# A change to a kernel

A Trainium2 kernel in raw Bass. Each change is traced through the code before it is run; then its result is given, and at the end why.

## The inputs

From the reference program:

~~~python
D_MODEL = 1024
BATCH = 1
SEQ = 512
DEPTH = 2
N_MIXERS = 2
N_RET_LAYERS = (DEPTH + 1) // 2
N_CONV_LAYERS = DEPTH // 2
RET_HEADS = 4
RET_DK = 256
RET_DV = 512
RET_QK = RET_HEADS * RET_DK
RET_V = RET_HEADS * RET_DV
RET_IN = 2 * RET_QK + 2 * RET_V
RET_CHUNK = 128
ROPE_BASE = 10000.0
CONV_WIDTH = 31
MOE_GROUPS = 4
MOE_EXPERTS_PER_GROUP = 8
MOE_EXPERTS = MOE_GROUPS * MOE_EXPERTS_PER_GROUP
MOE_TOPK = 2
MOE_FF = 512
MOE_BLOCK = 128
NORM_EPS = 1e-6
kernel_name = "hybrid_retention_conformer_hmoe"
_drawn_inputs = setup_inputs
def setup_inputs(seed: int = 0) -> dict:
    key = jax.random.key(seed)
    ks = iter(jax.random.split(key, 32))
    D = D_MODEL
    f32 = jnp.float32
    def nrm(shape, scale):
        return jax.random.normal(next(ks), shape, f32) * scale
    x = jax.random.normal(next(ks), (BATCH, SEQ, D), f32)
    offs = jax.random.randint(next(ks), (BATCH, 1), 0, 1024, dtype=jnp.int32)
    positions = (jnp.arange(SEQ, dtype=jnp.int32)[None, :] + offs).astype(jnp.int32)
    return {
        "x": x,
        "positions": positions,
        "norm_mix_g": 1.0 + nrm((DEPTH, D), 0.01),
        "norm_ffn_g": 1.0 + nrm((DEPTH, D), 0.01),
        "ret_w_in": nrm((N_RET_LAYERS, D, RET_IN), D ** -0.5),
        "ret_head_g": 1.0 + nrm((N_RET_LAYERS, RET_V), 0.01),
        "ret_w_out": nrm((N_RET_LAYERS, RET_V, D), RET_V ** -0.5),
        "conv_w_pw1": nrm((N_CONV_LAYERS, D, 2 * D), D ** -0.5),
        "conv_b_pw1": nrm((N_CONV_LAYERS, 2 * D), 0.01),
        "conv_w_dw": nrm((N_CONV_LAYERS, CONV_WIDTH, D), CONV_WIDTH ** -0.5),
        "conv_b_dw": nrm((N_CONV_LAYERS, D), 0.01),
        "conv_ln_g": 1.0 + nrm((N_CONV_LAYERS, D), 0.01),
        "conv_ln_b": nrm((N_CONV_LAYERS, D), 0.01),
        "conv_w_pw2": nrm((N_CONV_LAYERS, D, D), D ** -0.5),
        "conv_b_pw2": nrm((N_CONV_LAYERS, D), 0.01),
        "moe_w_rg": nrm((DEPTH, D, MOE_GROUPS), D ** -0.5),
        "moe_b_rg": nrm((DEPTH, MOE_GROUPS), 0.01),
        "moe_w_re": nrm((DEPTH, D, MOE_EXPERTS), D ** -0.5),
        "moe_b_re": nrm((DEPTH, MOE_EXPERTS), 0.01),
        "moe_w_gate": nrm((DEPTH, MOE_EXPERTS, D, MOE_FF), D ** -0.5),
        "moe_w_up": nrm((DEPTH, MOE_EXPERTS, D, MOE_FF), D ** -0.5),
        "moe_w_down": nrm((DEPTH, MOE_EXPERTS, MOE_FF, D), MOE_FF ** -0.5),
        "final_norm_g": 1.0 + nrm((D,), 0.01),
    }
def setup_inputs(seed=0):
    import zlib
    import numpy as np
    out = dict(_drawn_inputs(seed))
    spreads = {}
    factors = {'ret_head_g': 12.794,
     'conv_b_pw1': 3.908,
     'conv_b_dw': 3.539,
     'conv_ln_g': 33.315,
     'conv_ln_b': 32.31,
     'conv_b_pw2': 21.432,
     'moe_b_rg': 15.118,
     'final_norm_g': 32.057,
     'norm_ffn_g': 5.572,
     'moe_b_re': 4.593}
    for name, (base, spread) in spreads.items():
        noise = np.random.default_rng([zlib.crc32(name.encode()), seed]).standard_normal(out[name].shape)
        drawn = base * np.exp(spread * noise) if base else spread * noise
        out[name] = jnp.asarray(drawn.astype(out[name].dtype))
    for name, factor in factors.items():
        out[name] = (out[name] * factor).astype(out[name].dtype)
    return out
~~~

## The kernel

This version passes the check below. Parts that the changes do not touch are left out, as marked.

~~~python
from contextlib import ExitStack
import numpy as np
import concourse.bass as bass
from concourse import mybir
ALU = mybir.AluOpType
ACT = mybir.ActivationFunctionType
F32 = mybir.dt.float32
F32R = mybir.dt.float32r
I32 = mybir.dt.int32
U32 = mybir.dt.uint32
AX = mybir.AxisListType.X
P = 128
S = 512
D = 1024
NT = S // P
KT = D // P
HEADS, DK, DV = 4, 256, 512
QK, RV = HEADS * DK, HEADS * DV
WIDTH = 31
PAD = WIDTH - 1
# ... lines 21 to 25 left out
BLK = 32
QW = D // 4
GRP = 8
NBLK = 72
# ... lines 30 to 33 left out
NWT = 4
TILES = 8
C_ID, C_TRI, C_ONE, C_IOTA, C_MOD = 0, 128, 256, 384, 456
C_INV, C_QOFF, C_REV4, C_REV32, C_A = 584, 585, 586, 590, 622
C_EYE, NCONST = 630, 662
G_MIX, G_FFN, G_HEAD, B_PW1, B_DW, LN_G, LN_B, W_DW = 0, 16, 32, 48, 64, 72, 80, 88
NPAR = W_DW + KT * WIDTH
DEPTH = 3
# ... lines 42 to 49 left out
class Link:
    def __init__(self, eng, sem):
        self.eng, self.sem, self.n = eng, sem, 0
    def sent(self, ins):
        ins.then_inc(self.sem, 1)
        self.n = self.n + 1
    def wait(self):
        self.eng.wait_ge(self.sem, self.n)
# ... lines 58 to 60 left out
def program(nc, x_in, pos_in, const_in, decay_in, par_in, w_qk, w_v, w_g, w_out, w_pw1, w_pw2, b_pw2,
            w_router, b_router, w_gu0, w_gu1, w_down, g_final, out):
    with ExitStack() as ctx:
        def sb(name, shape, dt=F32):
            return ctx.enter_context(nc.sbuf_tensor(name, shape, dt))
        def sem(name):
            return ctx.enter_context(nc.semaphore(name))
        def sems(name, n):
            return [sem(f"{name}{i}") for i in range(n)]
        def next_tensor():
            return -(-nc.sbuf_base // 32) * 32
        ps = ctx.enter_context(nc.psum_tensor("ps", [P, 8, 512], F32))
        ring_at = next_tensor()
        ring = sb("ring", [P, NSLOT, SLOT])
        x = sb("x", [P, NT, D])
        hT_at = next_tensor()
        hT = sb("hT", [P, KT, S])
        area_a_at = next_tensor()
        area_a = sb("area_a", [P, 4096])
        area_b_at = next_tensor()
        area_b = sb("area_b", [P, KT * (S + PAD)])
        area_c_at = next_tensor()
        area_c = sb("area_c", [P, 6144])
        trig_at = next_tensor()
        trig = sb("trig", [P, 2, S])
        const = sb("const", [P, NCONST])
        par = sb("par", [P, NPAR])
        wr = sb("wr", [P, NL, KT, NG + NE])
        bias_2 = sb("bias_2", [P, D])
        bias_r = sb("bias_r", [P, NL, NG + NE])
        small = sb("small", [P, 64])
        counting = sb("counting", [P, 2, P], F32R)
        cum = sb("cum", [P, NE + 2], I32)
        idx = sb("idx", [P, NBLK], I32)
        idx_s = sb("idx_s", [P, GRP], I32)
        wts = sb("wts", [P, 2, NT])
        pos = sb("pos", [P, 2 * NT])
        both_hot = sb("both_hot", [P, 2 * NT, BLK])
        block_rows = sb("block_rows", [P, NT, BLK])
        hg = sb("hg", [P, QW])
# ... lines 101 to 106 stand in the diff
        hT_hi = over("hT_hi", [P, KT, S], hT_at, 0)
        w_hi = over("w_hi", [P, NWT, 512], ring_at, 4 * SLOT)
        w_lo = over("w_lo", [P, NWT, 512], ring_at, 4 * SLOT + NWT * 512)
        hT_lo = over("hT_lo", [P, KT, S], ring_at, 5 * SLOT)
        oT_hi = over("oT_hi", [P, NT, S], area_a_at, 2048)
        oT_lo = over("oT_lo", [P, NT, S], area_c_at, 2048)
# ... lines 113 to 117 left out
        ones = const[:, C_ONE:C_ONE + P]
        eps = small[:, 0:1]
        ss = small[:, 4:8]
        rt = small[:, 8:12]
        rstd = small[:, 12:16]
        group_exp = small[:, 48:64]
        expert_exp = small[:, 16:20]
        x_rstd, x_rstd2, x_eps, x_ss, x_rt = (small[:, n:n + 4] for n in range(20, 40, 4))
# ... lines 126 to 129 left out
        diag_more = trig[:, :, :].rearrange("p a (m i) -> p (a m) i", i=BLK)
        v = area_b[:, 0:2048].rearrange("p (j s) -> p j s", j=NT)
        sg = area_b[:, 2048:4096].rearrange("p (j s) -> p j s", j=NT)
        uT = area_b[:, :].rearrange("p (c s) -> p c s", c=KT)
        qT = area_c[:, 0:1024].rearrange("p (d s) -> p d s", d=2)
        kT = area_c[:, 1024:2048].rearrange("p (d s) -> p d s", d=2)
        tmp = area_c[:, 2048:4096].rearrange("p (d s) -> p d s", d=4)
        ang, turns, low, wrap = (tmp[:, n, :] for n in range(4))
        sin, cos = trig[:, 0, :], trig[:, 1, :]
        decay = area_c[:, 4096:6144].rearrange("p (h s) -> p h s", h=HEADS)
# ... lines 140 to 146 stand in the diff
                 hT[:, 0:4, :].rearrange("p k s -> p (k s)"), hT[:, 4:8, :].rearrange("p k s -> p (k s)")]
        room = area_c[:, route_at:route_at + GRP * QW]
        logitsT = area_c[0:NG + NE, route_at:route_at + S]
# ... lines 150 to 159 left out
        count, blocks, upto = room[:, 1832:1864].bitcast(I32), room[:, 1864:1896], room[:, 1896:1928]
        places = [ring[:, n, :] for n in range(NSLOT)] + \
            [area_c[:, 0:SLOT], area_b[:, 0:SLOT], hT[:, :, :].rearrange("p k s -> p (k s)")]
# ... lines 163 to 168 stand in the diff
        decay_loaded = sem("decay_loaded")
        par_loaded = sem("par_loaded")
        router_loaded = sem("router_loaded")
        pos_loaded = sem("pos_loaded")
        gfin_loaded = sem("gfin_loaded")
        y_loaded = [sems(f"y_loaded{l}_", NT) for l in range(NL)]
        out_stored = sem("out_stored")
        dve_link = sem("dve_link")
        act_link = sem("act_link")
        root_ready = sem("root_ready")
        x_root_ready, x_scale_ready = sem("x_root_ready"), sem("x_scale_ready")
        xn_ready = sem("xn_ready")
        hT_mm = sem("hT_mm")
        hT_even = sem("hT_even")
        hT_odd = sem("hT_odd")
        hi_ready, lo_ready, tile_used = sem("hi_ready"), sem("lo_ready"), sem("tile_used")
        hThi_ready, hTlo_ready, oTlo_ready = sem("hThi_ready"), sem("hTlo_ready"), sem("oTlo_ready")
        combined = sem("combined")
        trig_arg = sem("trig_arg")
        trig_ready = sem("trig_ready")
        sc_mm, pv_mm, tr_mm = (sem(n) for n in ("sc_mm", "pv_mm", "tr_mm"))
        rot_ready, sT_ready, on_ready, x_added = (
            sem(n) for n in ("rot_ready", "sT_ready", "on_ready", "x_added"))
# ... lines 192 to 202 stand in the diff
            return sems(name, NL)
        wts_ready, rstd_ready, logitT_ready, logitT_mm, logit_mm, exp_arg, exp_ready, onehot_ready, rank_mm, cum_ready, spread_ready, idx_mm, idx_ready = (
            both(n) for n in ("wts_ready", "rstd_ready", "logitT_ready", "logitT_mm", "logit_mm", "exp_arg", "exp_ready", "onehot_ready", "rank_mm", "cum_ready",
# ... lines 206 to 221 left out
        pw1_tiles = 4 * TILES
        def diagonal(c, n):
            return diag[:, c, n, :] if n < DIAGS else diag_more[:, (n - DIAGS) * KT + c, :]
        def tile_column(output, k):
            return (k % 4) * D + (k // 4) * 512 if output else k * 512
# ... lines 227 to 229 left out
        def _(sp):
# ... lines 231 to 237 left out
            sp.dma_start(area_b[:, 0:S].bitcast(I32), pos_in.partition_broadcast(P)).then_inc(pos_loaded, 16)
# ... lines 239 to 255 left out
            def first_experts(l, tiles):
                sources = [(w_gu0, 0), (w_gu1, 0), (w_down, 0), (w_gu0, 1), (w_gu1, 1), (w_down, 1)]
                for s, (w, e) in enumerate(sources):
                    if s < 4:
                        sp.wait_ge(lo_ready, tiles[s])
                    elif s == 4:
                        sp.wait_ge(tile_used, NWT + tiles[4])
                    load_slot(s, w[l, e])
            first_experts(0, [ret_tiles - n * TILES for n in (3, 2, 1, 0, 0)])
            for l in range(NL):
# ... lines 266 to 310 left out
                if l == 0:
                    for n in range(2):
                        sp.wait_ge(lo_ready, ret_tiles + (n + 1) * TILES)
                        load_slot(n, w_pw2[n])
# ... lines 315 to 320 stand in the diff
                    load_slot(6, w_gu0[1, 2])
                    load_slot(7, w_gu1[1, 2])
                    sp.wait_ge(lo_ready, split + TILES)
# ... lines 324 to 326 left out
                    sp.wait_ge(tile_used, NWT + split + 2 * TILES)
# ... lines 328 to 334 left out
        def _(pool):
# ... lines 336 to 339 left out
            with pool.Fori(0, HEADS) as h:
                for s in range(4):
                    for k in range(TILES):
                        split_lo(4 * TILES * h + (s * TILES + k), k % NWT, s, tile_column(s == 3, k))
            scatter_bound = pool.to_reg(8 * S - 1)
            for l in range(NL):
                def scatter(b):
                    pool.indirect_dma_start(
                        y_dram[l], bass.IndirectOffsetOnAxis(ap=idx_s[:, b:b + 1].bitcast(U32), axis=0),
                        y_out[:, b, :], None, bounds_check=scatter_bound, oob_is_err=False) \
# ... lines 350 to 362 stand in the diff
                total = pool.value_load(cum[0:1, NE:NE + 1], min_val=NE, max_val=NBLK - GRP)
                steps = pool.value_load(cum[0:1, NE + 1:NE + 2], min_val=NE // GRP - 1, max_val=NBLK // GRP - 2)
                with pool.Fori(0, steps) as g:
# ... lines 366 to 387 left out
        def _(act):
            link = Link(act, act_link)
            def norm_roots(n, x_ready):
                for i in range(NT):
                    x_ready(i)
                    link.done(nc.scalar.activation(xn[:, i, :], x[:, i, :], ACT.Square, accum_out=ss[:, i:i + 1]))
                    nc.scalar.activation(rt[:, i:i + 1], ss[:, i:i + 1], ACT.Sqrt, bias=eps,
                                         scale=1.0 / D).then_inc(root_ready, 1)
# ... lines 396 to 398 left out
            def norm_hi(n, m, gain):
                for k in range(KT):
                    act.wait_ge(hT_mm, KT * n + k + 1)
                    nc.scalar.activation(hT_hi[:, k, :], ps[:, k, :], ACT.Copy,
                                         scale=par[:, gain + k:gain + k + 1]).then_inc(hThi_ready, 1)
# ... lines 404 to 431 left out
            act.dma_start(par[:, :], par_in).then_inc(par_loaded, 16)
            act.wait_ge(par_loaded, 16)
            norm_hi(0, 0, G_MIX)
            for h in range(HEADS):
# ... lines 436 to 441 left out
                if h == 0:
                    for i in range(NT):
                        act.wait_ge(x_loaded[i], 16)
                        link.sent(nc.scalar.activation(xn[:, i, :], x[:, i, :], ACT.Square,
# ... lines 446 to 448 left out
                    nc.scalar.activation(x_rt, x_ss, ACT.Sqrt, bias=eps, scale=1.0 / D).then_inc(x_root_ready, 1)
                split(0, NWT, TILES)
# ... lines 451 to 456 left out
                split(2, 0, NWT)
                act.wait_ge(tile_used, 4 * TILES * h + (2 * TILES + NWT))
                if h == 0:
                    act.wait_ge(x_scale_ready, 1)
                for i in range(NT):
                    nc.scalar.activation(v[:, i, :], ps[:, B + i, :], ACT.Copy, scale=x_rstd2[:, i:i + 1]) \
                        .then_inc(v_ready, 1)
                split(2, NWT, TILES)
                act.wait_ge(slot_loaded[3], 16 * h + 16)
                split(3, 0, NWT)
                act.wait_ge(tile_used, 4 * TILES * h + (3 * TILES + NWT))
                for i in range(NT):
                    nc.scalar.activation(sg[:, i, :], ps[:, A + i, :], ACT.Silu, scale=x_rstd[:, i:i + 1]) \
                        .then_inc(sg_ready, 1)
                for i in range(NT):
                    act.wait_ge(pv_mm, 4 * h + (i + 1))
                    nc.scalar.activation(squares[:, i, :], ps[:, B + i, :], ACT.Square,
                                         accum_out=ss[:, i:i + 1]).then_inc(act_head, 1)
                    act.wait_ge(act_head, 4 * h + (i + 1))
                    nc.scalar.activation(rt[:, i:i + 1], ss[:, i:i + 1], ACT.Sqrt, bias=x_eps[:, i:i + 1],
                                         scale=1.0 / DV).then_inc(oroot_ready, 1)
                for f in range(NT):
                    act.wait_ge(tr_mm, 4 * h + (f + 1))
                    nc.scalar.activation(oT_hi[:, f, :], ps[:, A + f, :], ACT.Copy,
                                         scale=par[:, 4 * h + G_HEAD + f:4 * h + G_HEAD + f + 1]).then_inc(oT_ready, 1)
                split(3, NWT, TILES)
            turned_x(1)
# ... lines 484 to 489 stand in the diff
                for n in range(first, last):
                    if n % TILES == 0:
                        s = n // TILES % 4
                        act.wait_ge(slot_loaded[s], expert_base(1, s) - in_conv[s] + (16 if n < pw1_tiles else 32))
                    split_hi(ret_tiles + n, n % NWT, n // TILES % 4, tile_column(False, n % TILES))
            split_conv(0, TILES)
            for j in range(4):
                split_conv((j + 1) * TILES, (j + 1) * TILES + NWT)
                act.wait_ge(tile_used, ret_tiles + (j + 1) * TILES + NWT)
                for c in (2 * j, 2 * j + 1):
                    if c >= 2:
                        act.wait_ge(u_ready, c - 1)
                    nc.scalar.activation(sig[:, c % 2, :], ps[:, 4 * (j % 2) + 2 + c % 2, :], ACT.Sigmoid,
# ... lines 503 to 518 stand in the diff
                                     scale=par[:, LN_G + k:LN_G + k + 1]).then_inc(zh_ready, 1)
                act.wait_ge(zh_ready, k + 1)
                nc.scalar.copy(hT_hi[:, k, :], z[:, k, :]).then_inc(hThi_ready, 1)
            split_conv(pw1_tiles + NWT, pw1_tiles + 2 * TILES)
# ... lines 523 to 526 left out
            norm_roots(3, lambda i: act.wait_ge(combined, NT + i + 1))
        @block.tensor
        def _(pe):
# ... lines 530 to 536 left out
            def turn_x(added, count):
                for k in range(KT):
                    for i in range(NT):
                        if k == 0:
                            pe.wait_ge(added, count - NT)
                        elif k == KT // 2:
                            pe.wait_ge(added, count - NT + i + 1)
                        last = nc.tensor.transpose(ps[:, k, i * P:(i + 1) * P], x[:, i, k * P:(k + 1) * P], ident)
                    last.then_inc(hT_mm, 1)
            def stay_awake(bank, times):
                for _ in range(times):
                    nc.tensor.matmul(ps[:, bank, :], ident, const[:, 0:512], start=True, stop=True)
# ... lines 549 to 552 left out
            def product(number, bank, weights_stand, operand=None, begin=True, last=True, tiles=range(TILES),
                        split=None, turned=None, done=None):
                tokens = operand or (hT_hi, hT_lo)
                for k in tiles:
                    w = (w_hi[:, k % NWT, :], w_lo[:, k % NWT, :])
# ... lines 558 to 622 left out
            def one_block(l, t, turn, s_gu0, s_gu1, s_down):
# ... lines 624 to 626 left out
                for n, (s, done) in enumerate(((s_gu0, gu_half), (s_gu1, gu_mm))):
                    pe.wait_ge(slot_loaded[s], 16 * turn + (expert_base(l, s) + 16))
                    for k in range(KT // 2):
                        for g in range(4):
                            last = nc.tensor.matmul(ps[32 * g:32 * g + 32, 2, 0:256], hgT[:, n * (KT // 2) + k, :],
                                                    gate_up[n][:, k, :, g * P:(g + 1) * P],
                                                    start=(n == 0 and k == 0), stop=(n == 1 and k == KT // 2 - 1),
                                                    tile_position=(0, 32 * g))
# ... lines 635 to 647 left out
            def experts(l):
                with pe.Fori(0, LOOPED // DEPTH) as turn:
                    for n in range(DEPTH):
                        slots = slots_of[n]
                        first = pe.value_load(cum[0:1, bass.ds(DEPTH * turn + n, 1)], min_val=0, max_val=NBLK - 2)
# ... lines 653 to 655 left out
                for e in range(LOOPED, NE):
                    first = pe.value_load(cum[0:1, e:e + 1], min_val=0, max_val=NBLK - 2)
# ... lines 658 to 660 left out
            pe.sem_inc(tile_used, NWT)
# ... lines 662 to 670 left out
            stay_awake(0, 4)
            with pe.Fori(0, HEADS // 2) as pair:
                for odd in range(2):
# ... lines 674 to 682 left out
                    for j in range(NT):
                        pe.wait_ge(v_ready, 4 * h + (j + 1))
                        for d in range(2):
                            last = nc.tensor.matmul(ps[:, B + j, 0:S - j * P], kT[:, d, j * P:(j + 1) * P],
                                                    qT[:, d, j * P:S], start=(d == 0), stop=(d == 1))
# ... lines 688 to 704 left out
                    for n, at in enumerate((B, A)):
                        if n:
                            pe.wait_ge(oTlo_ready, 4 * h + 4)
                        product(tile(3), at, False, operand=(oT_hi, oT_lo), tiles=range(4 * n, 4 * n + 4),
                                turned=(4 * h if n == 0 else None))
# ... lines 710 to 715 stand in the diff
            stay_awake(0, 2)
            for j in range(4):
# ... lines 718 to 728 stand in the diff
                        for r in range(4):
                            rows, cols = square(r, c)
# ... lines 731 to 753 stand in the diff
            for n in range(2):
                product(lambda k: ret_tiles + pw1_tiles + n * TILES + k, 4 * n, False, split=(2 * KT, 0),
                        done=pw2_mm)
            turn_x(x2_added, 2 * NT)
            route(1)
            experts(1)
        @block.vector
        def _(dve):
            link = Link(dve, dve_link)
            V = nc.vector
            def scale_norm(n, tiles=range(NT)):
                for i in tiles:
                    dve.wait_ge(root_ready, 4 * (n - 1) + i + 1)
                    link.done(V.reciprocal(rstd[:, i:i + 1], rt[:, i:i + 1]))
                    if n < 4:
                        V.tensor_scalar(xn[:, i, :], x[:, i, :], rstd[:, i:i + 1], None, ALU.mult) \
                            .then_inc(xn_ready, 1)
                    else:
                        V.scalar_tensor_tensor(out=xn[:, i, :], in0=x[:, i, :], scalar=rstd[:, i:i + 1],
                                               in1=gfin[:, :], op0=ALU.mult, op1=ALU.mult).then_inc(xn_ready, 1)
# ... lines 774 to 780 left out
            def norm_lo(n, m, gain):
                for k in range(KT):
                    dve.wait_ge(hThi_ready, KT * m + k + 1)
                    V.scalar_tensor_tensor(out=hT_lo[:, k, :], in0=ps[:, k, :], scalar=par[:, gain + k:gain + k + 1],
                                           in1=hT_hi[:, k, :].bitcast(F32), op0=ALU.mult, op1=ALU.subtract) \
                        .then_inc(hTlo_ready, 1)
            def first_max(l, scores, best, rev, n, oh, ready=None):
                shape = [P, NT, n]
                link.done(V.tensor_tensor(eq[:, :, 0:n], scores, best.unsqueeze(2).to_broadcast(shape), ALU.is_equal))
                link.done(V.tensor_tensor(eq[:, :, 0:n], eq[:, :, 0:n], rev.unsqueeze(1).to_broadcast(shape), ALU.mult))
                link.done(V.tensor_reduce(pick[:, :], eq[:, :, 0:n], AX, ALU.max))
                ins = V.tensor_tensor(oh, eq[:, :, 0:n], pick[:, :].unsqueeze(2).to_broadcast(shape), ALU.is_equal)
                if ready is None:
                    link.done(ins)
                else:
                    ins.then_inc(ready, 1)
            def know_rows(l, t):
                first = isinstance(t, int) and t == 0
# ... lines 799 to 808 left out
                V.tensor_scalar(pos[:, :], pos[:, :], -float(BLK), None, ALU.add).then_inc(hot_step[l], 1)
            def turned_block(l, t, gain):
                dve.wait_ge(t1_mm[l], t + 1)
                for c in range(2):
                    ins = V.tensor_tensor(
# ... lines 814 to 823 left out
            def route(l, gain):
# ... lines 825 to 872 left out
                V.scalar_tensor_tensor(out=pos[:, :], in0=base[:, :], scalar=float(BLK), in1=rank[:, :],
                                       op0=ALU.mult, op1=ALU.add).then_inc(hot_step[l], 1)
# ... lines 875 to 898 left out
                V.tensor_scalar(idx[:, :], table, 4.0, const[:, C_QOFF:C_QOFF + 1],
                                ALU.mult, ALU.add).then_inc(idx_ready[l], 1)
# ... lines 901 to 906 left out
                V.tensor_tensor(wts[:, 1, :], wts[:, 0, :], expert_exp, ALU.mult).then_inc(wts_ready[l], 1)
            def expert_blocks(l, gain):
                total = dve.value_load(cum[0:1, NE:NE + 1], min_val=NE, max_val=NBLK - 1)
                with dve.Fori(0, total) as t:
                    dve.wait_ge(silu_ready[l], t + 1)
                    V.tensor_tensor(a_e[:, :], sg_e[:, :], ps[:, 2, P:2 * P], ALU.mult).then_inc(act_ready[l], 1)
# ... lines 913 to 916 left out
            def combine(l, n):
                dve.wait_ge(wts_ready[l], 1)
                for i in range(NT):
                    dve.wait_ge(y_loaded[l][i], 16)
                    for k in range(2):
                        ins = V.scalar_tensor_tensor(out=x[:, i, :], in0=ytile[i][:, k * D:(k + 1) * D],
# ... lines 923 to 926 left out
                    ins.then_inc(combined, 1)
# ... lines 928 to 930 left out
            V.memset(small[:, 0:4], EPS).then_inc(pad_zero, 1)
# ... lines 932 to 951 left out
            V.tensor_tensor(x_rstd2, x_rstd, x_rstd, ALU.mult).then_inc(x_scale_ready, 1)
# ... lines 953 to 960 left out
            with dve.Fori(0, HEADS // 2) as pair:
                for odd in range(2):
                    h, A, B = 2 * pair + odd, *banks_of[odd]
                    for n, dst in enumerate((qT, kT)):
                        lo, hi = ps[:, A + 2 * n, :], ps[:, A + 2 * n + 1, :]
                        if n == 0:
                            dve.wait_ge(tile_used, 4 * TILES * h + (TILES + NWT))
                        if n == 1:
                            dve.wait_ge(rot_ready, 4 * h + 2)
                        V.tensor_tensor(tmp[:, 0, :], lo, cos, ALU.mult)
                        V.tensor_tensor(tmp[:, 1, :], hi, sin, ALU.mult)
                        V.tensor_tensor(tmp[:, 2, :], lo, sin, ALU.mult)
                        V.tensor_tensor(tmp[:, 3, :], hi, cos, ALU.mult).then_inc(dve_head, 1)
                        dve.wait_ge(dve_head, 2 * h + (n + 1))
                        V.tensor_tensor(dst[:, 0, :], tmp[:, 0, :], tmp[:, 1, :], ALU.subtract).then_inc(rot_ready, 1)
                        V.tensor_tensor(dst[:, 1, :], tmp[:, 2, :], tmp[:, 3, :], ALU.add).then_inc(rot_ready, 1)
                    for j in range(NT):
                        dve.wait_ge(sc_mm, 4 * h + (j + 1))
                        V.tensor_tensor(sT[:, j, j * P:S], ps[:, B + j, 0:S - j * P],
                                        decay[:, bass.ds(h, 1), 0:S - j * P].rearrange("p a s -> p (a s)"),
                                        ALU.mult).then_inc(sT_ready, 1)
                    for i in range(NT):
# ... lines 983 to 986 left out
                        V.scalar_tensor_tensor(out=sg[:, i, :], in0=ps[:, B + i, :], scalar=rstd[:, i:i + 1],
                                               in1=sg[:, i, :], op0=ALU.mult, op1=ALU.mult).then_inc(on_ready, 1)
                    for f in range(NT):
                        dve.wait_ge(oT_ready, 4 * h + (f + 1))
                        V.scalar_tensor_tensor(out=oT_lo[:, f, :], in0=ps[:, A + f, :],
                                               scalar=par[:, bass.ds(4 * h + (G_HEAD + f), 1)],
                                               in1=oT_hi[:, f, :].bitcast(F32), op0=ALU.mult, op1=ALU.subtract) \
                            .then_inc(oTlo_ready, 1)
                    for m in range(8):
                        i, n = m % 4, m // 4
                        if i == 0:
                            dve.wait_ge(tile_used, 4 * TILES * h + (3 * TILES + 4 * (n + 1) + NWT))
                        V.tensor_tensor(x[:, i, n * 512:(n + 1) * 512], x[:, i, n * 512:(n + 1) * 512], ps[:, (A if n else B) + i, :],
                                        ALU.add).then_inc(x_added, 1)
# ... lines 1001 to 1003 left out
            route(0, G_FFN)
            expert_blocks(0, G_FFN)
            combine(0, 2)
# ... lines 1007 to 1012 stand in the diff
                    at = W_DW + c * WIDTH + HELD[c // 4] + n
                    many = min(DIAGS, WIDTH - HELD[c // 4] - n)
                    dst = diag_more[:, c::KT, :][:, 0:many, :] if n else diag[:, c, 0:many, :]
                    V.tensor_tensor(dst, const[:, C_EYE:C_EYE + BLK].unsqueeze(1).to_broadcast([P, many, BLK]),
                                    par[:, at:at + many].unsqueeze(2).to_broadcast([P, many, BLK]),
                                    ALU.mult).then_inc(diag_ready, 1)
            link.wait()
            def glu(j):
                for c in (2 * j, 2 * j + 1):
                    dve.wait_ge(sig_ready, c + 1)
                    V.scalar_tensor_tensor(out=uT[:, c, PAD:PAD + S], in0=ps[:, 4 * (j % 2) + c % 2, :],
                                           scalar=par[:, B_PW1 + c:B_PW1 + c + 1], in1=sig[:, c % 2, :],
                                           op0=ALU.add, op1=ALU.mult).then_inc(u_ready, 1)
            glu(0)
            taps = steps = 0
            for m in range(ROUNDS):
                for pair in range(2):
                    if m == 1:
                        dve.wait_ge(u_ready, 6 + 2 * pair)
                    last = [0, 0]
                    for k in range(HELD[m]):
                        for c in (2 * pair, 2 * pair + 1):
# ... lines 1035 to 1037 left out
                            if steps in (1, 1 + 2 * HELD[0]):
                                dve.wait_ge(u_ready, 2 + 2 * pair)
                            at = W_DW + (4 * m + c) * WIDTH + k
                            if k == 0:
                                ins = V.tensor_scalar(held[m][:, c, :], uT[:, 4 * m + c, 0:S], par[:, at:at + 1], None,
                                                      ALU.mult)
                            else:
                                dve.wait_ge(dve_conv, last[c % 2])
                                ins = V.scalar_tensor_tensor(out=held[m][:, c, :], in0=uT[:, 4 * m + c, k:k + S],
                                                             scalar=par[:, at:at + 1], in1=held[m][:, c, :],
                                                             op0=ALU.mult, op1=ALU.add)
                            if k == HELD[m] - 1:
                                ins.then_inc(held_ready, 1)
                            else:
                                ins.then_inc(dve_conv, 1)
                                taps = taps + 1
                                last[c % 2] = taps
# ... lines 1055 to 1070 stand in the diff
            for k in range(KT):
                dve.wait_ge(hThi_ready, 2 * KT + k + 1)
                V.tensor_tensor(hT_lo[:, k, :], z[:, k, :], hT_hi[:, k, :].bitcast(F32), ALU.subtract) \
# ... lines 1074 to 1076 left out
            for n in range(2):
                for i in range(NT):
                    if i < 3:
                        dve.wait_ge(pw2_mm, 3 * n + i + 1)
                    else:
                        dve.wait_ge(tile_used, NWT + ret_tiles + pw1_tiles + (n + 1) * TILES)
                    V.tensor_tensor(x[:, i, n * 512:(n + 1) * 512], x[:, i, n * 512:(n + 1) * 512],
                                    ps[:, 4 * n + i, :], ALU.add).then_inc(x2_added, 1)
# ... lines 1085 to 1092 left out
def shape_constants():
# ... lines 1094 to 1099 left out
    c[:, C_MOD:C_MOD + P] = p % BLK
    c[:, C_INV] = np.float32(10000.0) ** (-np.arange(P, dtype=np.float32) / np.float32(P))
    c[:, C_QOFF] = p // BLK - 4
    c[:, C_EYE:C_EYE + BLK] = p[:, None] % BLK == np.arange(BLK)[None, :]
# ... lines 1104 to 1113 left out
def kernel(**inputs):
# ... lines 1115 to 1123 left out
    par = np.concatenate([columns(a["norm_mix_g"]), columns(a["norm_ffn_g"]), columns(a["ret_head_g"]),
# ... lines 1125 to 1130 left out
    def tiled(w):
        rows, cols = w.shape[2:]
# ... lines 1133 to 1156 left out
~~~

## The check

Each version is built for the chip and then run in the instruction-level simulator with its race detector on. The run must end, and the outputs must be finite and agree with the reference within bounds. A version can fail by a data race, a semaphore race, a deadlock, NaN or inf, wrong values, a read of memory that it has not written, or a refusal by the build. The simulator fills memory that was never written with NaN and refuses most reads of bytes that still belong to an earlier tile.

## Change 1, to the kernel above

~~~diff
--- before.py
+++ after.py
@@ -101,6 +101,7 @@
         hgT = sb("hgT", [P, KT, BLK])
         sg_e = sb("sg_e", [P, P])
         a_e = sb("a_e", [P, P])
+        bias_dw = sb("bias_dw", [P, KT])
         aT_e = sb("aT_e", [P, P])
         def over(name, shape, under, words):
             return nc.alloc_sbuf_tensor_at(name, shape, F32R, offset=under + 4 * words)
@@ -140,7 +141,9 @@
         z = area_c[:, 0:4096].rearrange("p (c s) -> p c s", c=KT)
         sig = area_c[:, 4096:5120].rearrange("p (b s) -> p b s", b=2)
         ln_root, ln_scale = sig[:, 0, :], sig[:, 1, :]
-        z_sum = area_c[:, 5120:5632]
+        tap_sums = sig[:, 0, 0:P]
+        means, square_sums = area_c[:, 5120:5632], area_c[:, 5632:6144]
+        bias_mean = small[:, 40:41]
         held = [z[:, 4:8, :], ring[:, 2, 0:2048].rearrange("p (c s) -> p c s", c=4)]
         z_squares = area_a[:, :].rearrange("p (c s) -> p c s", c=KT)
         ytile = [area_a[:, 0:2048], area_a[:, 2048:4096],
@@ -163,6 +166,9 @@
         gfin = trig[:, :, :].rearrange("p a s -> p (a s)")
         y_out = area_c[:, 4096:4096 + GRP * QW].rearrange("p (b c) -> p b c", b=GRP)
         y_dram = [nc.dram_tensor(f"y_dram{l}", [8 * S, QW], F32, kind="Internal").ap() for l in range(NL)]
+        tap_dram = nc.dram_tensor("tap_dram", [WIDTH * (PAD + S + 1)], F32, kind="Internal").ap()
+        tap_rows = tap_dram[0:WIDTH * (PAD + S)].rearrange("(k t) -> k t", t=PAD + S)
+        tap_slanted = tap_dram.rearrange("(k t) -> k t", t=PAD + S + 1)[:, 0:S]
         slot_loaded = sems("slot_loaded", 3 * DEPTH)
         x_loaded = sems("x_loaded", NT)
         const_loaded = sem("const_loaded")
@@ -192,11 +198,11 @@
         v_ready, sg_ready, oroot_ready, oT_ready = (
             sem(n) for n in ("v_ready", "sg_ready", "oroot_ready", "oT_ready"))
         act_head, dve_head, dve_norm = sem("act_head"), sem("dve_head"), sem("dve_norm")
-        diag_ready, held_ready, conv_mm, zv_ready, z_summed = (
-            sem(n) for n in ("diag_ready", "held_ready", "conv_mm", "zv_ready", "z_summed"))
-        sig_ready, u_ready, z_ready, mean_mm, centred, squared, var_mm, lnroot_ready, zn_ready, \
+        diag_ready, held_ready, conv_mm, zv_ready, bias_mm, bias_ready, tap_mm, taps_summed, taps_stored, taps_loaded, square_mm, squares_ready, squared_v = (
+            sem(n) for n in ("diag_ready", "held_ready", "conv_mm", "zv_ready", "bias_mm", "bias_ready", "tap_mm", "taps_summed", "taps_stored", "taps_loaded", "square_mm", "squares_ready", "squared_v"))
+        sig_ready, u_ready, z_ready, squared, var_mm, lnroot_ready, zn_ready, \
             zh_ready, pw2_mm, x2_added, pad_zero, dve_conv = (
-                sem(n) for n in ("sig_ready", "u_ready", "z_ready", "mean_mm", "centred", "squared", "var_mm",
+                sem(n) for n in ("sig_ready", "u_ready", "z_ready", "squared", "var_mm",
                                  "lnroot_ready", "zn_ready", "zh_ready", "pw2_mm", "x2_added", "pad_zero",
                                  "dve_conv"))
         def both(name):
@@ -315,6 +321,14 @@
                     split = ret_tiles + pw1_tiles
                     sp.wait_ge(lo_ready, split)
                     load_slot(3, w_gu0[1, 1])
+                    sp.wait_ge(taps_summed, 1)
+                    sp.dma_start(tap_rows[:, 0:PAD], uT[0:WIDTH, 0, 0:PAD]).then_inc(taps_stored, 16)
+                    for q in range(4):
+                        sp.dma_start(tap_rows[:, PAD + q * P:PAD + (q + 1) * P],
+                                     tap_sums[BLK * q:BLK * q + WIDTH, :]).then_inc(taps_stored, 16)
+                    sp.wait_ge(taps_stored, 16 * 5)
+                    for r in range(4):
+                        sp.dma_start(means[BLK * r:BLK * r + WIDTH, :], tap_slanted).then_inc(taps_loaded, 16)
                     sp.wait_ge(conv_mm, ROUNDS)
                     load_slot(2, w_down[1, 0])
                     sp.wait_ge(hTlo_ready, 3 * KT)
@@ -350,13 +364,6 @@
                         .then_inc((scattered_lo if b < GRP // 2 else scattered_hi)[l], 16)
                 if l == 1:
                     for n in range(pw1_tiles + 2 * TILES):
-                        if n == pw1_tiles + NWT:
-                            pool.wait_ge(z_ready, 2)
-                            nc.gpsimd.tensor_tensor(z_sum, z[:, 0, :], z[:, 1, :], ALU.add).then_inc(z_summed, 1)
-                            for c in (2, 3):
-                                pool.wait_ge(z_ready, c + 1)
-                                pool.wait_ge(z_summed, c - 1)
-                                nc.gpsimd.tensor_tensor(z_sum, z_sum, z[:, c, :], ALU.add).then_inc(z_summed, 1)
                         split_lo(ret_tiles + n, n % NWT, n // TILES % 4, tile_column(False, n % TILES))
                 pool.wait_ge(idx_ready[l], 1)
                 pool.sem_inc(y_free[l], GRP)
@@ -484,6 +491,8 @@
             norm_roots(0, lambda i: act.wait_ge(x_added, 8 * HEADS + 8))
             expert_norm(0)
             expert_blocks(0)
+            act.wait_ge(bias_mm, 1)
+            nc.scalar.activation(bias_mean, ps[:, 0, 0:1], ACT.Copy, scale=-1.0 / D).then_inc(bias_ready, 1)
             norm_roots(1, lambda i: act.wait_ge(combined, i + 1))
             norm_hi(2, 1, G_MIX + KT)
             def split_conv(first, last):
@@ -503,16 +512,23 @@
                                          bias=par[:, B_PW1 + KT + c:B_PW1 + KT + c + 1]).then_inc(sig_ready, 1)
                 if j < 3:
                     split_conv((j + 1) * TILES + NWT, (j + 2) * TILES)
-            for first, n in ((0, 4), (4, 2)):
-                act.wait_ge(conv_mm, first // 4 + 1)
-                for c in range(first, first + n):
-                    nc.scalar.activation(z[:, c, :], ps[:, c, :], ACT.Identity,
-                                         bias=par[:, B_DW + c:B_DW + c + 1]).then_inc(z_ready, 1)
-            for c in range(KT):
-                act.wait_ge(centred, c + 1)
+            act.wait_ge(tap_mm, 1)
+            nc.scalar.activation(tap_sums, ps[:, 4, 0:P], ACT.Copy, scale=-1.0 / D).then_inc(taps_summed, 1)
+            act.wait_ge(conv_mm, 1)
+            for c in range(4):
+                nc.scalar.activation(z[:, c, :], ps[:, c, :], ACT.Identity,
+                                     bias=bias_dw[:, c:c + 1]).then_inc(z_ready, 1)
+            for c in range(4):
+                act.wait_ge(z_ready, c + 1)
                 nc.scalar.activation(z_squares[:, c, :], z[:, c, :], ACT.Square).then_inc(squared, 1)
+            act.wait_ge(square_mm, 1)
+            nc.scalar.activation(square_sums, ps[:, 0, :], ACT.Copy, scale=1.0 / BLK).then_inc(squares_ready, 1)
+            act.wait_ge(conv_mm, 2)
+            for c in (4, 5, 6):
+                nc.scalar.activation(z_squares[:, c, :], ps[:, c, :], ACT.Square,
+                                     bias=bias_dw[:, c:c + 1]).then_inc(squared, 1)
             act.wait_ge(var_mm, 1)
-            nc.scalar.activation(ln_root, ps[:, 3, :], ACT.Sqrt, bias=eps, scale=1.0 / D).then_inc(lnroot_ready, 1)
+            nc.scalar.activation(ln_root, ps[:, 1, :], ACT.Sqrt, bias=eps, scale=1.0 / D).then_inc(lnroot_ready, 1)
             for k in range(KT):
                 act.wait_ge(zn_ready, k + 1)
                 nc.scalar.activation(z[:, k, :], z[:, k, :], ACT.Silu, bias=par[:, LN_B + k:LN_B + k + 1],
@@ -710,6 +726,12 @@
             turn_x(x_added, 8 * HEADS + 8)
             route(0)
             experts(0)
+            pe.wait_ge(combined, 1)
+            for c in range(KT):
+                last = nc.tensor.matmul(ps[:, 0, 0:1], ones, par[:, B_DW + c:B_DW + c + 1], start=(c == 0),
+                                        stop=(c == KT - 1))
+            last.then_inc(bias_mm, 1)
+            pe.wait_ge(bias_ready, 1)
             turn_norm(2)
             pe.wait_ge(hThi_ready, KT + 1)
             pe.wait_ge(hTlo_ready, KT + 1)
@@ -718,11 +740,39 @@
                 if j >= 2:
                     pe.wait_ge(u_ready, 2 * j - 2)
                 product(lambda k: ret_tiles + j * TILES + k, 4 * (j % 2), True, split=(KT, 4))
+            def sum_taps():
+                for c in range(KT):
+                    for q in range(4):
+                        last = nc.tensor.matmul(ps[BLK * q:BLK * q + WIDTH, 4, 0:P],
+                                                par[:, W_DW + c * WIDTH:W_DW + (c + 1) * WIDTH],
+                                                uT[:, c, PAD + q * P:PAD + (q + 1) * P],
+                                                start=(c == 0), stop=(c == KT - 1), tile_position=(0, BLK * q))
+                last.then_inc(tap_mm, 1)
+            def subtract_mean(m, stop):
+                pe.wait_ge(taps_loaded, 16 * 4)
+                for r in range(4):
+                    rows = slice(BLK * r, BLK * r + WIDTH)
+                    last = nc.tensor.matmul(ps[:, 4 * m + r, :], ones[rows, :], means[rows, :], start=False,
+                                            stop=stop, tile_position=(BLK * r, 0))
+                return last
             def square(r, c):
                 return slice(32 * r, 32 * r + 32), slice(32 * c, 32 * c + 32)
             for m in range(ROUNDS):
                 pe.wait_ge(u_ready, (6, 8)[m])
                 for n in range(WIDTH - HELD[m]):
+                    if m == 0 and n == 8:
+                        pe.wait_ge(u_ready, KT)
+                        sum_taps()
+                    if m == 1 and n == 0:
+                        pe.wait_ge(taps_summed, 1)
+                    if m == 1 and n == 4:
+                        subtract_mean(0, True).then_inc(conv_mm, 1)
+                    if m == 1 and n == 13:
+                        pe.wait_ge(squared, 4)
+                        for c in range(4):
+                            last = nc.tensor.matmul(ps[BLK * c:BLK * c + BLK, 0, :], ones[:, 0:BLK], z_squares[:, c, :],
+                                                    start=True, stop=True, tile_position=(0, BLK * c))
+                        last.then_inc(square_mm, 1)
                     if n == 0 or n == DIAGS:
                         pe.wait_ge(diag_ready, KT if n == 0 else KT + 4)
                     for c in range(4):
@@ -731,23 +781,21 @@
                             nc.tensor.matmul(ps[cols, 4 * m + r, :], diagonal(4 * m + c, n)[rows, :],
                                              uT[rows, 4 * m + c, HELD[m] + n:HELD[m] + n + S],
                                              start=(n == 0), stop=False, tile_position=(32 * r, 32 * c))
+                if m == 1:
+                    subtract_mean(1, False)
+                    pe.wait_ge(squares_ready, 1)
+                    nc.tensor.matmul(ps[:, 1, :], ones, square_sums, start=True, stop=False)
                 pe.wait_ge(held_ready, 4 * m + 4)
                 for c in range(4):
                     for r in range(4):
                         rows, cols = square(r, c)
                         last = nc.tensor.matmul(ps[cols, 4 * m + r, :], const[rows, C_EYE:C_EYE + BLK],
-                                                held[m][rows, c, :], start=False, stop=True,
+                                                held[m][rows, c, :], start=False, stop=(m == 1),
                                                 tile_position=(32 * r, 32 * c))
-                last.then_inc(conv_mm, 1)
-            parts = ((z_sum, z_summed, 3), (z[:, 4, :], z_ready, 5), (z[:, 6, :], zv_ready, 1),
-                     (z[:, 5, :], z_ready, 6), (z[:, 7, :], zv_ready, 2))
-            for n, (part, ready, count) in enumerate(parts):
+            last.then_inc(conv_mm, 1)
+            for c, ready, count in ((4, squared, 5), (7, squared_v, 1), (5, squared, 6), (6, squared, 7)):
                 pe.wait_ge(ready, count)
-                last = nc.tensor.matmul(ps[:, 2, :], ones, part, start=(n == 0), stop=(n == len(parts) - 1))
-            last.then_inc(mean_mm, 1)
-            for c in range(KT):
-                pe.wait_ge(squared, c + 1)
-                last = nc.tensor.matmul(ps[:, 3, :], ones, z_squares[:, c, :], start=(c == 0), stop=(c == KT - 1))
+                last = nc.tensor.matmul(ps[:, 1, :], ones, z_squares[:, c, :], start=False, stop=(c == 6))
             last.then_inc(var_mm, 1)
             pe.wait_ge(u_ready, KT)
             stay_awake(4, 5)
@@ -1007,6 +1055,8 @@
             norm_lo(2, 1, G_MIX + KT)
             for i in range(NT):
                 link.sent(V.tensor_tensor(x[:, i, :], x[:, i, :], bias_2[:, :], ALU.add))
+            dve.wait_ge(bias_ready, 1)
+            link.sent(V.tensor_scalar(bias_dw[:, :], par[:, B_DW:B_DW + KT], bias_mean, None, ALU.add))
             link.sent(V.memset(uT[:, :, 0:PAD], 0.0))
             for n, lot in ((0, range(KT)), (DIAGS, range(4, KT))):
                 for c in lot:
@@ -1055,16 +1105,18 @@
                 if m == 0:
                     glu(3)
             dve.wait_ge(conv_mm, ROUNDS)
-            for c in (6, 7):
-                V.tensor_scalar(z[:, c, :], ps[:, c, :], par[:, B_DW + c:B_DW + c + 1], None, ALU.add) \
-                    .then_inc(zv_ready, 1)
-            dve.wait_ge(mean_mm, 1)
-            for c in range(KT):
-                V.scalar_tensor_tensor(out=z[:, c, :], in0=ps[:, 2, :], scalar=-1.0 / D, in1=z[:, c, :],
-                                       op0=ALU.mult, op1=ALU.add).then_inc(centred, 1)
+            for c in (7, 4, 5, 6):
+                if c != 7:
+                    dve.wait_ge(squared, c + 1)
+                V.tensor_scalar(z[:, c, :], ps[:, c, :], bias_dw[:, c:c + 1], None, ALU.add).then_inc(zv_ready, 1)
+                if c == 7:
+                    dve.wait_ge(zv_ready, 1)
+                    V.tensor_tensor(z_squares[:, c, :], z[:, c, :], z[:, c, :], ALU.mult).then_inc(squared_v, 1)
             dve.wait_ge(lnroot_ready, 1)
             link.done(V.reciprocal(ln_scale, ln_root))
+            dve.wait_ge(zv_ready, 4)
             def scale_z(k):
+                dve.wait_ge(z_ready, min(k + 1, 4))
                 V.tensor_tensor(z[:, k, :], z[:, k, :], ln_scale, ALU.mult).then_inc(zn_ready, 1)
             scale_z(0)
             scale_z(1)
~~~

### Trace

1. Hunks in order.
   - New SBUF `bias_dw` [128,8], 32 bytes a partition.
   - Names: `tap_sums` in `sig[:, 0, 0:128]`; `means` and `square_sums` in area_c 5120:5632 and 5632:6144; `bias_mean` in `small[:, 40:41]`.
   - DRAM `tap_dram` with two views.
   - Semaphores: `mean_mm`, `centred`, `z_summed` go; bias, tap and square semaphores come.
   - SP: five stores, four loads.
   - Pool: the `z_sum` additions go.
   - ACT: bias copy on bank 0, tap copy on bank 4, z for c 0..3, squares, root from bank 1.
   - PE: bias sum, `sum_taps`, `subtract_mean`, square sums in bank 0, variance in bank 1.
   - DVE: `bias_dw`; the last four z chunks in the order 7, 4, 5, 6.

2. Do the DRAM views match the convolution? `tap_dram` has 31*543 = 16833 words. `tap_rows` row k starts at 542k: 30 zeros, then 512 sums. `tap_slanted[k, t]` is word 543k+t, so row k, column k+t. The last word read is 30*543+511 = 16801, below 31*542 = 16802, so every word read was stored. Mean at t is the sum over k of T[k, t+k], which is what is loaded, with factor -1/D from the copy. Correct.

3. Is the DMA chain ordered? SP waits `taps_summed` 1; that follows `tap_mm`, which follows PE's `u_ready` KT, hence DVE's pad memset and its `link.wait()`. Five stores give 80, `sp.wait_ge(taps_stored, 16 * 5)` takes the total; four loads give 64, and PE waits for 64. The Trainium skill's DMA page says two DMAs in flight on one semaphore can fill each other's count, so for DMAs in flight together only their full total proves that the data landed, and both waits are for the full totals. Closed.

4. `sum_taps` writes bank 4, 31 partitions per quadrant, while round 0 uses banks 0..3. Bank 4's earlier contents (product j=3) were consumed before `u_ready` 8, which PE awaits. ACT then reads all 128 partitions; rows 31, 63, 95, 127 are older product data, and the stores and `means[rows, :]` skip them. Round 1 writes bank 4 only after `pe.wait_ge(taps_summed, 1)`. `tap_sums` overlays `sig`, whose last reader, glu(3), precedes `u_ready` 8. Closed.

5. Bias: PE waits `combined` 1, sums eight columns into `ps[:, 0, 0:1]`; ACT scales by -1/D; PE waits `bias_ready` before `turn_norm(2)` reuses banks. DVE waits `bias_ready`, writes `bias_dw`, and `link.wait()` precedes glu(0), from which ACT's later reads follow. `bias_mean` lies in no printed range of `small`; lines 126-129 are left out.

6. Round 0's group: held matmuls now end with stop False, and at m=1, n=4 `subtract_mean(0, True)` adds the means to banks 0..3 and signals `conv_mm` 1. Row tile r writes only bank r, as `square` does, so no two row tiles share a bank. Nobody reads banks 0..3 before `conv_mm` 1. In round 1, `subtract_mean(1, False)` is followed by held matmuls with stop, and the dedented `last.then_inc(conv_mm, 1)` runs once: total 2 = ROUNDS.

7. Do early squares overwrite diagonals? `z_squares` is area_a. The definition of `diag` is left out; if it lies in area_a channel by channel, chunks 0..3 belong to round 0, finished at `conv_mm` 1. Nothing further can be settled there.

8. Square sums: PE waits `squared` 4 at n=13; ACT's reads of banks 0..3 precede those squares through its `z_ready` waits. Each chunk's sum is repeated on 32 partitions; the 1/32 scale and the 128-row ones matmul restore the total in bank 1. Bank 1 then gains chunks 4, 7, 5, 6 with stop at 6. Counts 5, 6, 7 of `squared` and 1 of `squared_v` agree with the producers.

9. Deadlock? ACT waits `square_mm` (PE n=13), PE waits `squares_ready` (ACT right after). SP needs `lo_ready` split, met by pw1's tiles before round 0. ACT reaches `tap_mm` after its four pw1 splits. No cycle in the printed lines.

10. Last reads of banks 4..7. ACT reads 4, 5, 6 for squares and signals `squared` 5, 6, 7. DVE reads bank 7, squares it (`squared_v`), then for c = 4, 5, 6 runs `dve.wait_ge(squared, c + 1)` and `V.tensor_scalar(z[:, c, :], ps[:, c, :], ...)`. ACT and DVE never share a bank there: DVE reads bank 4 after ACT has left it.

11. Who keeps PE off bank 4 until DVE has read it? After the variance, PE runs `last.then_inc(var_mm, 1)`, `pe.wait_ge(u_ready, KT)`, `stay_awake(4, 5)`. The latter issues five matmuls into `ps[:, 4, :]`. `u_ready` 8 was met long before. PE's other waits are `squared` 5..7 (ACT) and `squared_v` 1, which DVE signals before its bank 4 read. DVE's bank 4 read signals `zv_ready`, and the only remaining waits on it in the printed code are DVE's own. PE's removed mean loop waited `z_ready` 5 and 6 and `zv_ready` 1 and 2, which held `stay_awake` behind every evacuation; nothing replaces that.

12. Can it overlap? ACT's squared 5 releases both DVE's bank 4 read and, two squares later, PE. DVE first does two operations on chunk 7, and PE waits for the second of them through `squared_v` 1; after that PE needs only the remaining matmuls and their `squared` waits before writing bank 4. No schedule is enforced. The Trainium skill's PSUM page says TensorE writing while VectorE reads the same bank and quadrant collides, without arbitration. If PE goes first, chunk 4 is also read as the constant product.

13. Remaining: the pw2 product into banks 4..7 needs hT_hi for all chunks, hence DVE's `zv_ready` 4 and `scale_z`; ordered. `scale_z` waits `z_ready` up to 4, which ACT supplies. `ln_root` overwrites `tap_sums` after `var_mm`, after the stores. All close.

14. Weighing: the arithmetic, counts and DMA chain hold. The unordered pair is DVE's `ps[:, 4, :]` read against the bank 4 writes of `stay_awake(4, 5)`, with no semaphore path on any schedule. The forecast is a data race on PSUM bank 4; the doubt is whether actual timing keeps the two apart unnoticed.

Verdict before the run: it fails with a data race (chance of passing: 10 in 100).

### Result

The version failed with a data race.

~~~text
PsumBankConflict: PSUM bank conflict (core 0): PE WRITE(ps) and the earlier DVE READ(ps) both use PSUM bank 4, partitions 0-31, and nothing orders them: the earlier instruction is DVE instruction #737 and engine PE is only synchronized with DVE instructions through #736.
Prior Instruction I-6636 : DVE TensorScalarPtr wait:S[squared]>=5 out=[dt.float32@area_c_set+2048:[[6144, 128], [1, 512]]] in=[dt.float32@ps_set+2048:[[4096, 128], [1, 512]], dt.float32@bias_dw_set+4:[[8, 128], [1, 1]]] op0=AluOpType.add reverse0=False op1=AluOpType.bypass reverse1=False apply_transpose=False is_tensor_scalar_addr=False is_scalar_tensor_tensor=False is_tensor_tensor_scan=False negate_second_output=False  update:S[zv_ready]++1
Current Instruction I-4871 :  PE Matmult wait:S[u_ready]>=8 out=[dt.float32@ps_set+2048:[[4096, 128], [1, 512]]] in=[dt.float32@const_set:[[662, 128], [1, 512]], dt.float32@const_set:[[662, 128], [1, 128]]] start_tensor_calc=True stop_tensor_calc=True tile_size=(128, 128) tile_position=(0, 0) 
~~~

## Trying a fix

Step 11 found this fault: I-6636, DVE #737, is the chunk 4 read of `ps` bank 4, and I-4871 is the first matmul of `stay_awake(4, 5)`, held only by `u_ready` 8. PE must wait for `zv_ready` 2, since chunk 4 comes second after 7.

~~~diff
--- before.py
+++ after.py
@@ -798,5 +798,5 @@
                 last = nc.tensor.matmul(ps[:, 1, :], ones, z_squares[:, c, :], start=False, stop=(c == 6))
             last.then_inc(var_mm, 1)
-            pe.wait_ge(u_ready, KT)
+            pe.wait_ge(zv_ready, 2)
             stay_awake(4, 5)
             for n in range(2):
~~~

The second `zv_ready` increment comes from the bank 4 read itself, and that read waits for ACT's, so both readers precede the matmuls. The third and fourth increments follow in DVE order, so the count is safe. No cycle arises: DVE needs only `squared` 5 and `conv_mm`, already supplied. The replaced `u_ready` wait was met before round 1. The later product reaches banks 4 to 7 through DVE's `zv_ready` 4. A fault in the unreached tail remains the main risk. Chance of passing: 88 in 100.

The patched version passed the check.

The pass confirms that `zv_ready` 2 orders both readers of bank 4 before `stay_awake(4, 5)`; it shows nothing of a chip, where the patched version was not run. The patch cures the fault and keeps the whole change. It gives up the overlap of these matmuls with DVE's bank 4 read; warming up in bank 3, already evacuated, would keep it (not run). The forecast's ordering of the later product rests on left-out lines.

## Why change 1 failed

Two engines that use one PSUM bank and quadrant, whether they read or write, need an ordering between them; the message applies that rule to a write after a read.

The starting kernel had the same `stay_awake(4, 5)`, protected by the waits of PE's mean loop, which the change removed.

A run on a chip could go wrong too: the Trainium skill's PSUM page says that such a collision is not arbitrated, raises an error and mostly corrupts the read.

The trace in hindsight. The forecast was right, and step 11 decided it. Step 12 correctly left the timing open: the message settles that the pair is unordered, not how often it would overlap on a chip.

The figures of step 2 recount: 31*543 = 16833, 30*543+511 = 16801, 31*542 = 16802. Step 10 holds for banks 4 to 6, since DVE waits for `squared` c + 1.

Steps 5 and 7 mark their left-out lines. Step 13's ordering of the pw2 product rests on waits in left-out lines of `product`. The patched version keeps the arithmetic and the DMA chain unchanged, so their open doubts close as far as the simulator goes.

To carry over. When a change moves PSUM evacuations to another engine or removes a loop of matmuls with waits, list every later PE write to those banks, warm-up matmuls such as `stay_awake` included. Find for each the semaphore path that orders it after every engine that reads the bank.
